# A change to a kernel

A Trainium2 kernel in Tile for eight cores. Each change is traced through the code before it is run; then its result is given, and at the end why.

## The inputs

From the reference program:

~~~python
D_MODEL = 1024
BATCH = 1
SEQ = 1024
DEPTH = 1
HEAD_DIM = 64
N_HEADS_DIL = 8
N_HEADS_FOX = 8
D_DIL = N_HEADS_DIL * HEAD_DIM
D_FOX = N_HEADS_FOX * HEAD_DIM
D_MIX = D_DIL + D_FOX
D_IN = 3 * D_DIL + 3 * D_FOX + N_HEADS_FOX
DILATED_BRANCHES = ((128, 1), (512, 4), (2048, 16))
SEG = 128
BLOCK_Q = 128
N_BUCKETS = 32
MAX_DISTANCE = 2048
N_GROUPS = 4
EXPERTS_PER_GROUP = 8
N_EXPERTS = N_GROUPS * EXPERTS_PER_GROUP
TOP_K_IN_GROUP = 2
D_EXPERT = 256
EPS = 1e-6
SCALE = HEAD_DIM ** -0.5
NEG_INF = -1e30
kernel_name = "hymba_dilated_fox_hmoe_layer"
_drawn_inputs = setup_float32
def setup_float32(seed: int = 0) -> dict:
    key = jax.random.key(0)
    ks = jax.random.split(key, 20)
    f32 = jnp.float32
    nrm = lambda k, shape, s: jax.random.normal(k, shape, f32) * s
    return {
        "x": nrm(ks[0], (BATCH, SEQ, D_MODEL), 1.0),
        "w_in": nrm(ks[1], (DEPTH, D_MODEL, D_IN), D_MODEL ** -0.5),
        "b_forget": 2.0 + nrm(ks[2], (DEPTH, N_HEADS_FOX), 0.5),
        "attn_norm": 1.0 + nrm(ks[3], (DEPTH, D_MODEL), 0.02),
        "out_norm_dil": 1.0 + nrm(ks[4], (DEPTH, D_DIL), 0.02),
        "out_norm_fox": 1.0 + nrm(ks[5], (DEPTH, D_FOX), 0.02),
        "w_out": nrm(ks[6], (DEPTH, D_MIX, D_MODEL), D_MIX ** -0.5),
        "ffn_norm": 1.0 + nrm(ks[7], (DEPTH, D_MODEL), 0.02),
        "w_router_group": nrm(ks[8], (DEPTH, D_MODEL, N_GROUPS), D_MODEL ** -0.5),
        "b_router_group": nrm(ks[9], (DEPTH, N_GROUPS), 0.01),
        "w_router_expert": nrm(ks[10], (DEPTH, D_MODEL, N_EXPERTS), D_MODEL ** -0.5),
        "b_router_expert": nrm(ks[11], (DEPTH, N_EXPERTS), 0.01),
        "w_expert_gate": nrm(ks[12], (DEPTH, N_EXPERTS, D_MODEL, D_EXPERT), D_MODEL ** -0.5),
        "w_expert_up": nrm(ks[13], (DEPTH, N_EXPERTS, D_MODEL, D_EXPERT), D_MODEL ** -0.5),
        "w_expert_down": nrm(ks[14], (DEPTH, N_EXPERTS, D_EXPERT, D_MODEL), D_EXPERT ** -0.5),
        "rel_bias": nrm(ks[15], (N_BUCKETS, N_HEADS_DIL), 0.5),
        "final_norm": 1.0 + nrm(ks[16], (D_MODEL,), 0.02),
    }
def setup_float32(seed=0):
    import zlib
    import numpy as np
    out = dict(_drawn_inputs(seed))
    spreads = {}
    factors = {'out_norm_dil': 3.134,
     'out_norm_fox': 3.173,
     'ffn_norm': 2.757,
     'b_router_group': 6.914,
     'b_router_expert': 4.002,
     'final_norm': 2.867}
    for name, (base, spread) in spreads.items():
        noise = np.random.default_rng([zlib.crc32(name.encode()), seed]).standard_normal(out[name].shape)
        drawn = base * np.exp(spread * noise) if base else spread * noise
        out[name] = __import__('jax').numpy.asarray(drawn.astype(out[name].dtype))
    for name, factor in factors.items():
        out[name] = (out[name] * factor).astype(out[name].dtype)
    return out
def setup_inputs():
    return {k: jnp.asarray(v).astype(jnp.bfloat16) for k, v in setup_float32(0).items()}
~~~

## The kernel

This version passes the check below. Parts that the changes do not touch are left out, as marked.

~~~python
import math
# ... lines 2 to 7 stand in the diff
ACT = mybir.ActivationFunctionType
AX = mybir.AxisListType
BF, F16, F32, U32 = dt.bfloat16, dt.float16, dt.float32, dt.uint32
ALL = ("core_a", "core_b", "hbm")
GROUPS = [list(range(8))]
DBG = None
def input_shard_spec():
    return {}
def _bucket_tables():
    d = np.arange(-127, 1025)
    dc = np.maximum(d, 1).astype(np.float32)
    large = 16 + (np.log(dc / np.float32(16)) / np.float32(math.log(2048 / 16)) * np.float32(16)).astype(np.int32)
    bucket = np.where(d < 16, np.maximum(d, 0), np.minimum(large, 31))
    onehot = np.zeros((32, 1152), np.float32)
    onehot[bucket, np.arange(1152)] = 1.0
    onehot[:, d < 0] = 0.0
    cnt = ((d <= 128).astype(int) + ((d % 4 == 0) & (d <= 512)) + (d % 16 == 0)).astype(np.float64)
    logc = np.where((d >= 0) & (cnt > 0), np.log(np.maximum(cnt, 1)), -1e30).astype(np.float32)
    return onehot, logc[None, :]
def kernel(tc, ins, outs):
    nc = tc.nc
    pid = nc.partition_id()
    V, A, G, PE, SP = nc.vector, nc.scalar, nc.gpsimd, nc.tensor, nc.sync
    bf = ml_dtypes.bfloat16
    def dbg(name, ap):
        if DBG is not None and name in DBG:
            SP.dma_start(out=DBG[name], in_=ap)
    onehot_np, logc_np = _bucket_tables()
    ident_np = np.eye(128, dtype=np.float32)
    ones_np = np.ones((128, 128), np.float32)
    striu_np = np.triu(ones_np, 1)
    mN_np = np.where(np.arange(128)[None, :] > np.arange(128)[:, None], -1e30, 0.0).astype(np.float32)
    iota_np = np.tile(np.arange(128, dtype=np.float32)[None, :], (128, 1))
    cbf_np = np.concatenate([ident_np, striu_np, ones_np, mN_np], axis=1).astype(bf)
# ... lines 42 to 48 stand in the diff
    lc_d = nc.inline_tensor(logc_np, name="lc")
    before_np = (np.arange(8)[None, :] < np.arange(8)[:, None]).astype(bf)
    before_d = nc.inline_tensor(before_np, name="before")
    cnt_np = np.concatenate([np.arange(33), np.ones(32)])[None, :].astype(np.float32)
    cnt_d = nc.inline_tensor(cnt_np, name="cnt")
    x_in = ins["x"]
    w_in = ins["w_in"]
    eps_c = 1e-6
    A.preload_act_table_set("natural_log_exp_and_others")
    with (
        tc.sbuf_pool(name="per", bufs=1) as per,
        tc.tile_pool(name="dram", bufs=1, space=bass.MemoryType.DRAM) as dram,
    ):
        def P(shape, dtype, name, bufs=1):
            return per.tile(shape, dtype, name=name, tag=name, bufs=bufs)
        patt = tc.sbuf_pool(name="patt", bufs=1, side="right")
        at = patt.__enter__()
        pa = tc.sbuf_pool(name="pa", bufs=1)
        a = pa.__enter__()
        def T(shape, dtype, name, bufs=1):
            return a.tile(shape, dtype, name=name, tag=name, bufs=bufs)
# ... lines 70 to 73 left out
        def load_w(eng, i, k0=0, k1=8):
            eng.dma_start(
                out=wraw[:, k0:k1, i * 64 : (i + 1) * 64],
                in_=w_in[0, k0 * 128 : k1 * 128, bass.ds(pid * 64 + offs[i], 64)].rearrange("(k p) c -> p k c", p=128),
            )
        def load_xT(hf, k0, nk):
            SP.dma_start_transpose(
# ... lines 81 to 84 left out
        ch = P([128, ch_np.shape[1]], F16, "ch")
# ... lines 86 to 90 left out
        with nc.allow_non_contiguous_dma(reason="small"):
            SP.dma_start(out=anb[:], in_=ins["attn_norm"][0, :].rearrange("(k p) -> p k", p=128))
        for i in range(4):
            load_w(A, i, 0, 4)
        load_xT(0, 0, 2)
        for i in range(4):
            load_w(SP, i, 4, 8)
        load_xT(0, 2, 2)
        load_xT(0, 4, 2)
        SP.dma_start(out=cbf[:], in_=cbf_d[:, :])
        load_xT(0, 6, 2)
        SP.dma_start(out=xo[:], in_=x_in[0, bass.ds(pid * 128, 128), :])
        load_xT(1, 0, 4)
        with nc.allow_non_contiguous_dma(reason="small"):
            SP.dma_start(out=rb[:], in_=ins["rel_bias"][:, bass.ds(pid, 1)])
        SP.dma_start(out=oh[:], in_=oh_d[:, :])
        SP.dma_start(out=lc[:], in_=lc_d[:, :])
        load_xT(1, 4, 4)
        load_w(SP, 4)
        load_w(SP, 5)
        with nc.allow_non_contiguous_dma(reason="small"):
            SP.dma_start(out=wraw[:, :, 384:385], in_=w_in[0, :, bass.ds(pid + 3072, 1)].rearrange("(k p) c -> p k c", p=128))
            SP.dma_start(out=bfo[:], in_=ins["b_forget"][0:1, bass.ds(pid, 1)].partition_broadcast(128))
        SP.dma_start(out=ch[:], in_=ch_d[:, :])
        ident, striu, onesb, mN = (cbf[:, i * 128 : (i + 1) * 128] for i in range(4))
# ... lines 116 to 121 stand in the diff
        NB = P([128, 1024], F32, "NB")
        rstd = P([128, 8, 1], F32, "rstd")
        rbc = P([128, 8, 128], F32, "rbc")
        osend = [P([128, 8, 64], F32, f"osend{h}") for h in range(2)]
        orecv = [P([128, 8, 64], F32, f"orecv{h}") for h in range(2)]
# ... lines 127 to 133 stand in the diff
        an = T([128, 8], F32, "an")
        V.tensor_copy(an[:], anb[:])
        def wprep(c0, c1, eng):
            for k in range(8):
                A.activation(out=whi[:, k, c0:c1], in_=wraw[:, k, c0:c1], func=ACT.Copy, scale=an[:, k : k + 1])
                eng.scalar_tensor_tensor(out=wlo[:, k, c0:c1], in0=wraw[:, k, c0:c1], scalar=an[:, k : k + 1], in1=whi[:, k, c0:c1], op0=ALU.mult, op1=ALU.subtract)
        rown = T([128, 2], F32, "rown")
# ... lines 141 to 146 left out
        G.memset(one4[:], 1.0)
# ... lines 148 to 150 left out
        psum = [
            tc.psum_pool(name="pss", bufs=4),
            tc.psum_pool(name="pspt", bufs=2),
            tc.psum_pool(name="pso", bufs=2),
        ]
        pss, pspt, pso = [p.__enter__() for p in psum]
# ... lines 157 to 160 left out
        def token_rstd():
            G.tensor_copy(identf[:], ident)
            junk = T([128, 1024], BF, "junk")
            A.activation(out=junk[:], in_=xo[:], func=ACT.Square, accum_out=rown[:, 0:1])
            V.tensor_scalar(out=rown[:, 1:2], in0=rown[:, 0:1], scalar1=1.0 / 1024, scalar2=eps_c, op0=ALU.mult, op1=ALU.add)
            G.tensor_tensor(out=rown[:, 1:2], in0=rown[:, 1:2], in1=nhalf[:, 0:1], op=ALU.pow)
            pr = bank(pso, "o")
            PE.matmul(pr[:, 0:128], rown[:, 1:2].broadcast_to([128, 128]), identf[:], start=True, stop=True)
            A.copy(rrow[:], pr[:, 0:128])
            with tc.collective(replica_groups=GROUPS, shared_outs=[rbc[:], rstd[:]], sems=2) as cc:
                i0 = cc.remote_dma_broadcast_einops(rbc[:], rrow[:], remote_sem=cc.sems[0], repeat="R p c -> S p R c")
                i1 = cc.remote_dma_broadcast_einops(rstd[:], rown[:, 1:2], remote_sem=cc.sems[1], repeat="R p c -> S p R c")
                cc.wait_inc(cc.sems[0], i0, acquire=[rbc[:]])
                cc.wait_inc(cc.sems[1], i1, acquire=[rstd[:]])
            V.scalar_tensor_tensor(out=ntriuf[:], in0=striu, scalar=-1.0, in1=ident, op0=ALU.mult, op1=ALU.subtract)
            G.memset(nonesf[:], -1.0)
        def qkproj(hf):
            sl = slice(hf * 512, (hf + 1) * 512)
            pp = [acc(), acc()]
            for k in range(8):
                for c in range(2):
                    for j, w in enumerate([whi, wlo]):
                        PE.matmul(pp[c][:], w[:, k, c * 128 : (c + 1) * 128], xT[:, k, sl], start=(k == 0 and j == 0), stop=(k == 7 and j == 1))
            return pp
        def qkout(hf, pp):
            sl = slice(hf * 512, (hf + 1) * 512)
            rb_ = rbc[:, hf * 4 : hf * 4 + 4].rearrange("p r c -> p (r c)")
            t32 = [T([128, 512], F32, f"t32{c}") for c in range(2)]
            for c in range(2):
                V.scalar_tensor_tensor(out=t32[c][:], in0=pp[c][:], scalar=0.125 if c == 0 else 1.0, in1=rb_, op0=ALU.mult, op1=ALU.mult)
            for c, H in enumerate([QH, KH]):
                A.copy(H[:, sl], t32[c][:])
            for c, (H, L) in enumerate([(QH, QL), (KH, KL)]):
                (V if hf == 0 else G).tensor_tensor(out=L[:, sl], in0=t32[c][:], in1=H[:, sl], op=ALU.subtract)
        def vproj(tp):
            ps = pspt.tile([128, 2, 256], F32, name="pt", tag="pt")
            for u in range(2):
                t = tp * 2 + u
                for k in range(8):
                    for j, w in enumerate([whi, wlo]):
                        PE.matmul(ps[:, u, 0:129], xT[:, k, t * 128 : (t + 1) * 128], w[:, k, 256:385], start=(k == 0 and j == 0), stop=(k == 7 and j == 1))
            return ps
        def vout(tp, ps):
            for u in range(2):
                t = tp * 2 + u
                A.activation(out=VR[:, t, :], in_=ps[:, u, 0:128], func=ACT.Copy, scale=rstd[:, t, 0:1])
# ... lines 207 to 210 left out
        def fgate(hf):
            sl = slice(hf * 4, hf * 4 + 4)
            z = zf[:, sl]
            V.tensor_scalar(out=z, in0=z, scalar1=bfo[:, 0:1], scalar2=None, op0=ALU.add)
            za = T([128, 4], F32, "za", bufs=2)
            V.scalar_tensor_tensor(out=za[:], in0=z, scalar=-1.0, in1=z, op0=ALU.mult, op1=ALU.max)
            yield
            A.activation(out=za[:], in_=za[:], func=ACT.Exp, scale=-1.0)
            A.activation(out=za[:], in_=za[:], func=ACT.Ln, bias=1.0)
# ... lines 220 to 224 left out
            PE.matmul(ts_, nonesf[:], lf[:, sl], start=True, stop=True)
            for tt in range(4):
                PE.matmul(pr[:, tt * 128 : (tt + 1) * 128], lf[:, hf * 4 + tt : hf * 4 + tt + 1].broadcast_to([128, 128]), ntriuf[:], start=True, stop=True)
            yield
            V.tensor_tensor_scan(out=inc[:, sl], data0=one4[:], data1=ts_, initial=0.0 if hf == 0 else inc[:, 3:4], op0=ALU.mult, op1=ALU.add)
            V.tensor_tensor(out=exc[:, sl], in0=inc[:, sl], in1=ts_, op=ALU.subtract)
            yield
            for tt in range(4):
                t = hf * 4 + tt
                A.activation(out=NB[:, t * 128 : (t + 1) * 128], in_=pr[:, tt * 128 : (tt + 1) * 128], func=ACT.Identity, bias=exc[:, t : t + 1])
            yield
        def biasvec():
            bvs = T([1, 1152], F32, "bvs")
            for c0 in range(0, 1152, 384):
                pb = bank(pso, "o")
                PE.matmul(pb[0:1, 0:384], rb[:], oh[:, c0 : c0 + 384], start=True, stop=True)
                V.tensor_tensor(out=bvs[:, c0 : c0 + 384], in0=pb[0:1, 0:384], in1=lc[:, c0 : c0 + 384], op=ALU.add)
            SP.dma_start(out=bv[:, :], in_=bvs[:])
            SP.dma_start(out=W[:], in_=bass.AP(bv.tensor, bv.offset, [[1, 128], [1, 1024]]))
# ... lines 244 to 267 left out
        def s_max(k, ci):
            for h, I in STEPS[k]:
# ... lines 270 to 276 left out
                V.tensor_tensor_reduce(
                    out=t_of[h, I][:, c0 : c0 + w], in0=bank_of[h, I, ci][:, 0:w], in1=b_, scale=-1.0,
                    scalar=3e38 if ci == 0 else md[:, h, I, 0:1], op0=ALU.add, op1=ALU.min,
                    accum_out=md[:, h, I, ci : ci + 1],
# ... lines 281 to 293 left out
        def p_pv(h, I):
            o = osum(h)
            for J in range(I + 1):
                for v_ in (VR, VL):
                    PE.matmul(o[:, I, :], ps_of[h, I][:, J, :], v_[:, J, h * 64 : (h + 1) * 64], start=(J == 0 and v_ is VR), stop=(J == I and v_ is VL))
        def p_norm(h, I):
            for sl in {2: [slice(0, 3)], 5: [slice(5, 8)], 3: [slice(3, 5)]}.get(I, []):
                V.reciprocal(out=rden[:, h, sl], in_=den[:, h, sl])
                V.tensor_tensor(out=osend[h][:, sl], in0=opsum[h][:, sl], in1=rden[:, h, sl].unsqueeze(2).broadcast_to([128, sl.stop - sl.start, 64]), op=ALU.mult)
# ... lines 303 to 332 left out
        for _ in range(14):
            fl = acc()
            PE.matmul(fl[:], fz[:, 0:128], fz[:], start=True, stop=True)
# ... lines 336 to 341 left out
        with nc.allow_non_contiguous_dma(reason="small"):
            SP.dma_start(out=g2b[:, 0], in_=ins["out_norm_dil"][0, :].rearrange("(k p) -> p k", p=128))
            SP.dma_start(out=g2b[:, 1], in_=ins["out_norm_fox"][0, :].rearrange("(k p) -> p k", p=128))
        G.tensor_copy(g2[:], g2b[:])
        fgb = P([128, 1024], BF, "fgb")
        SP.dma_start(out=fgb[:], in_=ins["ffn_norm"][0:1, :].partition_broadcast(128))
        ngb = P([128, 1024], BF, "ngb")
        SP.dma_start(out=ngb[:], in_=ins["final_norm"][:].unsqueeze(0).partition_broadcast(128))
        before = P([128, 8], BF, "before")
        SP.dma_start(out=before[:], in_=before_d[bass.ds(pid, 1), :].partition_broadcast(128))
        counts = P([1, 65], F32, "counts")
        SP.dma_start(out=counts[:], in_=cnt_d[:, :])
        iota32, one32 = counts[:, 0:33], counts[:, 33:65]
        brt = P([128, 36], BF, "brt")
        SP.dma_start(out=brt[:, 0:4], in_=ins["b_router_group"][0:1, :].partition_broadcast(128))
        SP.dma_start(out=brt[:, 4:36], in_=ins["b_router_expert"][0:1, :].partition_broadcast(128))
        wr = P([128, 8, 36], BF, "wr")
        fgc = P([128, 8], BF, "fgc")
        with nc.allow_non_contiguous_dma(reason="small"):
            SP.dma_start(out=wr[:, :, 0:4], in_=ins["w_router_group"][0].rearrange("(k p) c -> p k c", p=128))
            SP.dma_start(out=wr[:, :, 4:36], in_=ins["w_router_expert"][0].rearrange("(k p) c -> p k c", p=128))
            SP.dma_start(out=fgc[:], in_=ins["ffn_norm"][0, :].rearrange("(k p) -> p k", p=128))
        wrf = P([128, 8, 36], F32, "wrf")
        G.tensor_tensor(out=wrf[:], in0=wr[:], in1=fgc[:].unsqueeze(2).broadcast_to([128, 8, 36]), op=ALU.mult)
        zt = P([128, 1024], BF, "zt")
        G.memset(zt[:], 0.0)
        manual = tc.manual_schedule(engines={mybir.EngineType.PE, mybir.EngineType.DVE, mybir.EngineType.Activation})
        manual.__enter__()
# ... lines 370 to 377 left out
        G.tensor_copy(wo[0:1, 0, 0:1], KH[0:1, 0:1])
        SP.dma_start(out=wo[:], in_=ins["w_out"][0].rearrange("(k p) c -> p k c", p=128))
        wg = P([128, 4, 8, 256], BF, "wg")
        wu = P([128, 4, 8, 256], BF, "wu")
        wd = P([128, 4, 2, 1024], BF, "wd")
        for e in range(4):
            SP.dma_start(out=wg[:, e], in_=ins["w_expert_gate"][0, bass.ds(pid * 4 + e, 1)].rearrange("o (k p) c -> p (o k) c", p=128))
            SP.dma_start(out=wu[:, e], in_=ins["w_expert_up"][0, bass.ds(pid * 4 + e, 1)].rearrange("o (k p) c -> p (o k) c", p=128))
            SP.dma_start(out=wd[:, e], in_=ins["w_expert_down"][0, bass.ds(pid * 4 + e, 1)].rearrange("o (k p) c -> p (o k) c", p=128))
# ... lines 387 to 410 left out
        next(fg1)
        step(2)
        pa.__exit__(None, None, None)
        pb_ = tc.sbuf_pool(name="pb", bufs=1, reuse_waits="tile")
        b = pb_.__enter__()
        def B(shape, dtype, name, bufs=1):
# ... lines 417 to 423 stand in the diff
        for k in range(3, 9):
            step(k, lambda i: send_o(0) if i == 1 and k == 7 else send_o(1) if i == 2 and k == 8 else None)
        coll.__exit__(None, None, None)
        x1 = B([128, 1024], F32, "x1")
        x1a = B([128, 1024], F32, "x1a")
        ssq3 = B([128, 6], F32, "ssq3")
# ... lines 430 to 432 left out
        pos2 = B([128, 32, 2], F16, "pos2")
        vals = B([128, 8, 4, 3], F16, "vals")
# ... lines 435 to 439 left out
        if True:
            def osplit(h):
                of_ = orecv[h][:].rearrange("p r c -> p (r c)")
                for kk in range(0, 4, 2):
                    tp = tp3()
                    for k in range(kk, kk + 2):
                        PE.transpose(tp[:, k, :], of_[:, k * 128 : (k + 1) * 128], identf[:])
                    for k in range(kk, kk + 2):
                        A.activation(out=OH[h][0][:, k, :], in_=tp[:, k, :], func=ACT.Copy, scale=g2[:, h, k : k + 1])
                    for k in range(kk, kk + 2):
                        V.scalar_tensor_tensor(out=OH[h][1][:, k, :], in0=tp[:, k, :], scalar=g2[:, h, k : k + 1], in1=OH[h][0][:, k, :], op0=ALU.mult, op1=ALU.subtract)
            def onorm(h):
                junk3 = B([128, 8, 64], BF, "junk3", bufs=2)
                A.activation(out=junk3[:], in_=orecv[h][:], func=ACT.Square, accum_out=ssq3[:, h : h + 1])
                G.tensor_scalar(out=ssq3[:, h : h + 1], in0=ssq3[:, h : h + 1], scalar1=1.0 / 512, scalar2=eps_c, op0=ALU.mult, op1=ALU.add)
                G.tensor_tensor(out=rst3[:, h : h + 1], in0=ssq3[:, h : h + 1], in1=nhalf[:, 0:1], op=ALU.pow)
            def oproj(h, c, j):
                for k in range(4):
                    PE.matmul(yps[h][c][:], OH[h][j][:, k, :], wo[:, h * 4 + k, c * 512 : (c + 1) * 512], start=(j == 0 and k == 0), stop=(j == 1 and k == 3))
# ... lines 459 to 465 stand in the diff
            mall = B([128, 8, 32], BF, "mall")
            coll = tc.collective(replica_groups=GROUPS, shared_outs=[H2[:, :], msk[:], cwl[:], mall[:]], sems=6)
            cc = coll.__enter__()
            inch = []
            yps = [[acc(), acc()], [acc(), acc()]]
            osplit(0)
# ... lines 472 to 483 left out
            for c in range(2):
                cs = slice(c * 512, (c + 1) * 512)
                V.scalar_tensor_tensor(out=x1[:, cs], in0=yps[1][c][:], scalar=rst3[:, 1:2], in1=x1a[:, cs], op0=ALU.mult, op1=ALU.add)
                V.tensor_tensor(out=h2[c][:], in0=x1[:, cs], in1=fgb[:, cs], op=ALU.mult)
                inch.append(cc.remote_dma_broadcast_einops(H2[:, cs], h2[c][:], remote_sem=cc.sems[c], repeat="R p c -> S (R p) c"))
                junk4 = B([128, 512], BF, "junk4", bufs=2)
                tp = tp3()
                for k in range(4):
                    PE.transpose(tp[:, k, :], x1[:, (c * 4 + k) * 128 : (c * 4 + k + 1) * 128], identf[:])
                if c == 0:
                    oproj(1, 1, 1)
                A.activation(out=junk4[:], in_=x1[:, cs], func=ACT.Square, accum_out=ssq3[:, 2 + c : 3 + c])
                A.copy(x1T[:, c * 4 : c * 4 + 4], tp[:])
                if c == 0:
                    G.tensor_scalar(out=ssq3[:, 4:5], in0=ssq3[:, 2:3], scalar1=1.0 / 1024, scalar2=eps_c, op0=ALU.mult, op1=ALU.add)
            manual.__exit__(None, None, None)
            dbg("x1", x1[:])
            V.scalar_tensor_tensor(out=ssq3[:, 5:6], in0=ssq3[:, 3:4], scalar=1.0 / 1024, in1=ssq3[:, 4:5], op0=ALU.mult, op1=ALU.add)
            G.tensor_tensor(out=rst3[:, 2:3], in0=ssq3[:, 5:6], in1=nhalf[:, 0:1], op=ALU.pow)
            r3hl = B([128, 2], BF, "r3hl")
            G.tensor_copy(r3hl[:, 0:1], rst3[:, 2:3])
            G.tensor_tensor(out=r3hl[:, 1:2], in0=rst3[:, 2:3], in1=r3hl[:, 0:1], op=ALU.subtract)
            incr = cc.remote_dma_broadcast_einops(H2[:, 1024:1026], r3hl[:], remote_sem=cc.sems[4], repeat="R p c -> S (R p) c")
            pl = m3()
            for k in range(8):
                PE.matmul(pl[:, 0:36], x1T[:, k, :], wrf[:, k, :], start=(k == 0), stop=(k == 7))
            lg = B([128, 36], F32, "lg")
            V.scalar_tensor_tensor(out=lg[:], in0=pl[:, 0:36], scalar=rst3[:, 2:3], in1=brt[:], op0=ALU.mult, op1=ALU.add)
            dbg("lg", lg[:])
            sc = B([128, 16], F32, "sc")
            V.reduce_max(out=sc[:, 0:1], in_=lg[:, 0:4], axis=AX.X)
            V.tensor_scalar(out=sc[:, 1:2], in0=sc[:, 0:1], scalar1=-1.0, scalar2=None, op0=ALU.mult)
            ge = B([128, 4], F32, "ge")
            A.activation(out=ge[:], in_=lg[:, 0:4], func=ACT.Exp, bias=sc[:, 1:2], accum_out=sc[:, 2:3])
            pen = B([128, 4], F32, "pen")
            V.tensor_scalar(out=pen[:], in0=lg[:, 0:4], scalar1=sc[:, 0:1], scalar2=-1e30, op0=ALU.is_lt, op1=ALU.mult)
            sel = B([128, 4, 8], F32, "sel")
            V.tensor_tensor(out=sel[:], in0=lg[:, 4:36].rearrange("p (g e) -> p g e", g=4), in1=pen[:].unsqueeze(2).broadcast_to([128, 4, 8]), op=ALU.add)
# ... lines 522 to 524 left out
            smask = B([128, 32], BF, "smask")
            V.tensor_scalar(out=smask[:], in0=selv, scalar1=top[:, 1:2], scalar2=None, op0=ALU.is_ge)
            incm = cc.remote_dma_broadcast_einops(msk[:], smask[:], remote_sem=cc.sems[3], rearrange="R t (S e) -> S t R e")
            V.tensor_scalar(out=sc[:, 3:4], in0=top[:, 0:1], scalar1=-1.0, scalar2=None, op0=ALU.mult)
            ee = B([128, 32], F32, "ee")
            A.activation(out=ee[:], in_=selv, func=ACT.Exp, bias=sc[:, 3:4])
            warm = B([128, 1], F32, "warm")
            A.activation(out=warm[:], in_=ee[:, 0:1], func=ACT.Silu)
            cw = B([128, 32], F32, "cw")
            V.scalar_tensor_tensor(out=cw[:], in0=selv, scalar=top[:, 1:2], in1=ee[:], op0=ALU.is_ge, op1=ALU.mult, accum_out=sc[:, 4:5])
# ... lines 535 to 537 left out
            dbg("cw", cw[:])
            incc = cc.remote_dma_broadcast_einops(cwl[:], cw[:], remote_sem=cc.sems[2], rearrange="R t (S e) -> S t R e")
            inca = cc.remote_dma_broadcast_einops(mall[:], smask[:], remote_sem=cc.sems[5], repeat="R p e -> S p R e")
            cc.wait_inc(cc.sems[0], inch[0], acquire=[H2[:, 0:512]])
            cc.wait_inc(cc.sems[1], inch[1], acquire=[H2[:, 512:1024]])
            cc.wait_inc(cc.sems[4], incr, acquire=[H2[:, 1024:1026]])
            cc.wait_inc(cc.sems[3], incm, acquire=[msk[:]])
# ... lines 545 to 551 stand in the diff
            for t in range(7):
                PE.matmul(
# ... lines 554 to 575 stand in the diff
            xr = B([128, 4], F32, "xr")
            gi = [B([128, 1], U32, f"gi{e}") for e in range(4)]
            si = [B([128, 1], U32, f"si{e}") for e in range(4)]
            xg, ohs = [None] * 4, [None] * 4
            for e in range(4):
                oneh = ohs[e] = B([128, 8, 128], F16, f"oneh{e}")
                V.tensor_tensor(
                    out=oneh[:].rearrange("p t (a b) -> p t a b", b=2),
# ... lines 584 to 597 stand in the diff
                V.tensor_copy(idv[:].rearrange("p e v -> p (e v)"), pi[:, 0:12])
                V.tensor_scalar(out=ib[:], in0=idv[:, :, 1], scalar1=-1.0, scalar2=1.0, op0=ALU.mult, op1=ALU.add)
                V.scalar_tensor_tensor(out=ib[:], in0=ib[:], scalar=padrow[:, 0:1], in1=idv[:, :, 0], op0=ALU.mult, op1=ALU.add)
                for e in range(4):
                    V.tensor_copy(si[e][:], ib[:, e : e + 1])
# ... lines 603 to 615 stand in the diff
                nspill = B([1, 2], F32, "nspill")
                V.reduce_sum(out=nspill[:, 0:1], in_=flag[:], axis=AX.X)
                nsi = B([1, 1], mybir.dt.int32, "nsi")
                V.tensor_copy(nsi[:], nspill[:, 0:1])
                return ov, flag, nsi
            def xpose(e):
                V.tensor_tensor(out=xr[:, e : e + 1], in0=xg[e][:, 1024:1025], in1=xg[e][:, 1025:1026], op=ALU.add)
                V.tensor_scalar(out=xg[e][:, 0:1024], in0=xg[e][:, 0:1024], scalar1=xr[:, e : e + 1], scalar2=None, op0=ALU.mult)
                tp = ptx.tile([128, 8, 128], BF, name="tpx", tag="tpx")
                for k in range(8):
                    PE.transpose(tp[:, k, :], xg[e][:, k * 128 : (k + 1) * 128], ident)
                xgT = B([128, 8, 128], BF, "xgT", bufs=2)
                V.tensor_copy(xgT[:, 0:5], tp[:, 0:5])
# ... lines 629 to 635 stand in the diff
                    for q, wt in ((0, wg), (1, wu)):
                        for k in range(8):
                            PE.matmul(pg[:, q * 2 + c, :], wt[:, e, k, c * 128 : (c + 1) * 128], xgT[:, k, :], start=(k == 0), stop=(k == 7))
                    A.activation(out=sg[:, c], in_=pg[:, c, :], func=ACT.Silu)
                    V.tensor_tensor(out=he[:, c], in0=sg[:, c], in1=pg[:, 2 + c, :], op=ALU.mult)
                return he
            def down(e, he):
                ys = B([128, 1024], BF, "ys", bufs=2)
                for c in range(2):
                    yp = pyd.tile([128, 512], F32, name="yp", tag="yp")
                    for k in range(2):
                        PE.matmul(yp[:], he[:, k, :], wd[:, e, k, c * 512 : (c + 1) * 512], start=(k == 0), stop=(k == 1))
                    if c == 0:
                        A.activation(out=ys[:, 0:512], in_=yp[:], func=ACT.Copy, scale=idv[:, e, 2:3])
# ... lines 650 to 659 stand in the diff
                V.tensor_tensor(out=seq[:], in0=seq[:], in1=flag[:], op=ALU.mult)
                pick = B([1, 32, 32], F32, "pick")
                V.tensor_tensor(
                    out=pick[:], in0=seq[:].unsqueeze(1).broadcast_to([1, 32, 32]),
                    in1=iota32[:, 1:33].unsqueeze(2).broadcast_to([1, 32, 32]), op=ALU.is_equal,
                )
                V.tensor_tensor(out=pick[:], in0=pick[:], in1=iota32[:, 0:32].unsqueeze(1).broadcast_to([1, 32, 32]), op=ALU.mult)
                lst = B([1, 32], F32, "lst")
                V.reduce_sum(out=lst[:], in_=pick[:], axis=AX.X)
                lsti = B([1, 32], mybir.dt.int32, "lsti")
                V.tensor_copy(lsti[:], lst[:])
                cwo = B([128, 32], F32, "cwo")
                V.tensor_tensor(out=cwo[:], in0=cw[:], in1=ov[:], op=ALU.mult)
                hb = B([128, 1024], BF, "hb")
                V.scalar_tensor_tensor(out=hb[:], in0=x1[:], scalar=rst3[:, 2:3], in1=fgb[:], op0=ALU.mult, op1=ALU.mult)
                tp = ptx.tile([128, 8, 128], BF, name="tpx", tag="tpx")
                for k in range(8):
# ... lines 677 to 692 stand in the diff
                        for q, wt in ((0, sg_), (1, su_)):
                            for k in range(8):
                                PE.matmul(pg[:, q * 2 + c, :], wt[:, k, c * 128 : (c + 1) * 128], hT[:, k, :], start=(k == 0), stop=(k == 7))
                        A.activation(out=sg[:, c], in_=pg[:, c, :], func=ACT.Silu)
                        V.tensor_tensor(out=he[:, c], in0=sg[:, c], in1=pg[:, 2 + c, :], op=ALU.mult)
                    for c in range(2):
                        yp = pyd.tile([128, 512], F32, name="yp", tag="yp")
                        for k in range(2):
# ... lines 701 to 706 stand in the diff
                if e == 0:
                    for _ in range(4):
                        fl = pyd.tile([128, 512], F32, name="yp", tag="yp")
                        PE.matmul(fl[:], oneh[:, 0, :], oneh[:, 0:4, :], start=True, stop=True)
                    slots()
                if e == 2:
                    ov, flag, nsi = spill()
# ... lines 714 to 772 stand in the diff
~~~

## The check

Each version is built for the chip and then run in the instruction-level simulator with its race detector on. The run must end, and the outputs must be finite and agree with the reference within bounds. A version can fail by a data race, a semaphore race, a deadlock, NaN or inf, wrong values, a read of memory that it has not written, or a refusal by the build. The simulator fills memory that was never written with NaN and refuses most reads of bytes that still belong to an earlier tile. Tile gives a tile its slot at its first write; tiles of one tag take their slots in the order in which the code first writes them, while other ready work may be reordered; a deadlock over slots is found when the kernel is built.

## Change 1, to the kernel above

~~~diff
--- before.py
+++ after.py
@@ -2,6 +2,7 @@
 import numpy as np
 import ml_dtypes
 import concourse.bass as bass
+from concourse.libnrt import PhysicalAddress, get_dma_mask_from_physical, logical_to_physical_core_id
 from concourse import mybir
 dt = mybir.dt
 ALU = mybir.AluOpType
@@ -42,7 +43,9 @@
     vals_np = np.zeros((128, 8, 4, 3), np.float32)
     vals_np[..., 0] = (np.arange(8)[None, :] * 128 + np.arange(128)[:, None])[:, :, None]
     vals_np[..., 1] = 1.0
-    ch_np = np.concatenate([iota_np, vals_np.reshape(128, 96), ident_np], axis=1).astype(np.float16)
+    tile0_np = np.broadcast_to(np.repeat(np.arange(8) * 32, 4)[None, :], (128, 32))
+    row_np = (np.arange(128) % 32 + 256)[:, None]
+    ch_np = np.concatenate([iota_np, vals_np.reshape(128, 96), ident_np, tile0_np, row_np], axis=1).astype(np.float16)
     cbf_d = nc.inline_tensor(cbf_np, name="cbf")
     ch_d = nc.inline_tensor(ch_np, name="ch")
     oh_d = nc.inline_tensor(onehot_np.astype(bf), name="oh")
@@ -116,6 +119,7 @@
         identf, ntriuf, nonesf = (P([128, 128], F32, n) for n in ("identf", "ntriuf", "nonesf"))
         padrow = P([128, 1], F32, "padrow")
         iota, valsc, identh = ch[:, 0:128], ch[:, 128:224], ch[:, 224:352]
+        tile0, row32 = ch[:, 352:384], ch[:, 384:385]
         QH, QL, KH, KL = (P([128, 1024], BF, n) for n in ("QH", "QL", "KH", "KL"))
         VR, VL = P([128, 8, 128], F16, "VR"), P([128, 8, 128], F16, "VL")
         W = P([128, 1024], F32, "W")
@@ -127,7 +131,7 @@
         nhalf = P([128, 8], F32, "nhalf")
         G.memset(nhalf[:], -0.5)
         bv = dram.tile([1, 1152], F32, name="bv", tag="bv")
-        Y = dram.tile([1152, 1024], BF, name="Y", tag="Y")
+        Y = [dram.tile([384, 1024], BF, name=f"Y{e}", tag=f"Y{e}") for e in range(4)]
         H2 = dram.tile([1024, 1026], BF, name="H2", tag="H2")
         whi = T([128, 8, 385], BF, "whi")
         wlo = T([128, 8, 385], BF, "wlo")
@@ -417,7 +421,7 @@
             return b.tile(shape, dtype, name=name, tag=name, bufs=bufs)
         coll = tc.collective(replica_groups=GROUPS, shared_outs=[orecv[0][:], orecv[1][:]], sems=2)
         cc = coll.__enter__()
-        V.tensor_scalar(out=padrow[:], in0=valsc[:, 0:1], scalar1=1024.0, scalar2=None, op0=ALU.add)
+        V.tensor_scalar(out=padrow[:], in0=valsc[:, 0:1], scalar1=256.0, scalar2=None, op0=ALU.add)
         def send_o(h):
             inc_ = cc.remote_dma_broadcast_einops(orecv[h][:], osend[h][:], remote_sem=cc.sems[h], rearrange="R p S c -> S p R c")
             cc.wait_inc(cc.sems[h], inc_, acquire=[orecv[h][:]])
@@ -459,7 +463,8 @@
             def resid(c):
                 cs = slice(c * 512, (c + 1) * 512)
                 V.scalar_tensor_tensor(out=x1a[:, cs], in0=yps[0][c][:], scalar=rst3[:, 0:1], in1=xo[:, cs], op0=ALU.mult, op1=ALU.add)
-            SP.dma_start(out=Y[:, :].rearrange("(b p) c -> p b c", p=128), in_=zt[:].unsqueeze(1).broadcast_to([128, 9, 1024]))
+            for e in range(4):
+                SP.dma_start(out=Y[e][0:256, :].rearrange("(b p) c -> p b c", p=128), in_=zt[:].unsqueeze(1).broadcast_to([128, 2, 1024]))
             h2 = [B([128, 512], BF, f"h2{c}") for c in range(2)]
             msk = B([128, 8, 4], BF, "msk")
             cwl = B([128, 8, 4], F32, "cwl")
@@ -545,7 +550,6 @@
             cc.wait_inc(cc.sems[2], incc, acquire=[cwl[:]])
             cc.wait_inc(cc.sems[5], inca, acquire=[mall[:]])
             coll.__exit__(None, None, None)
-            G.tensor_copy(vals[:].rearrange("p t e v -> p (t e v)"), valsc)
             pp = m3()
             mflat = msk[:].rearrange("p t e -> p (t e)")
             PE.matmul(pp[:, 0:32], striu, mflat, start=True, stop=False)
@@ -554,22 +558,24 @@
                     pp[:, 4 * (t + 1) : 32].rearrange("p (t e) -> p t e", e=4), onesb,
                     msk[:, t, :].unsqueeze(1).broadcast_to([128, 7 - t, 4]), start=False, stop=(t == 6),
                 )
+            PE.matmul(pp[:, 32:64], striu, mflat, start=True, stop=True)
             V.scalar_tensor_tensor(out=pos[:], in0=mflat, scalar=-2048.0, in1=pp[:, 0:32], op0=ALU.mult, op1=ALU.add)
+            pq = B([128, 32], F16, "pq")
+            V.tensor_copy(pq[:], pp[:, 32:64])
             V.tensor_scalar(
                 out=pos2[:].rearrange("p (e t) b -> p t e b", e=4), in0=pos[:].rearrange("p (t e) -> p t e", e=4).unsqueeze(3).broadcast_to([128, 8, 4, 2]),
                 scalar1=2048.0, scalar2=None, op0=ALU.add,
             )
-            V.tensor_copy(vals[:, :, :, 2], cwl[:])
         for p in reversed(psum):
             p.__exit__(None, None, None)
         patt.__exit__(None, None, None)
         pc_ = tc.sbuf_pool(name="pc", bufs=1, reuse_waits="tile")
         b = pc_.__enter__()
         with (
-            tc.psum_pool(name="pid", bufs=1) as pidp,
             tc.psum_pool(name="ptx", bufs=2) as ptx,
             tc.psum_pool(name="pgu", bufs=2) as pgu,
-            tc.psum_pool(name="pyd", bufs=3) as pyd,
+            tc.psum_pool(name="pyd", bufs=2) as pyd,
+            tc.psum_pool(name="pz", bufs=1) as pz,
         ):
             idv = B([128, 4, 3], F32, "idv")
             ib = B([128, 4], F32, "ib")
@@ -584,14 +590,19 @@
                     in0=iota.rearrange("p (a b) -> p a b", b=2).unsqueeze(1).broadcast_to([128, 8, 64, 2]),
                     in1=pos2[:, e * 8 : e * 8 + 8].unsqueeze(2).broadcast_to([128, 8, 64, 2]), op=ALU.is_equal,
                 )
-                pi = pidp.tile([128, 512], F32, name="pi", tag="pi")
+                pi = pgu.tile([128, 512], F32, name="pi", tag="pg")
                 for t in range(8):
                     PE.matmul(pi[:, 0:1], oneh[:, t, :], valsc.rearrange("p (t e v) -> p t e v", t=8, e=4)[:, t, e, 0:1], start=(t == 0), stop=(t == 7))
                 V.tensor_copy(gi[e][:], pi[:, 0:1])
                 xg[e] = B([128, 1026], BF, f"xg{e}")
                 G.indirect_dma_start(out=xg[e][:], out_offset=None, in_=H2[:, :], in_offset=bass.IndirectOffsetOnAxis(ap=gi[e][:, 0:1], axis=0))
             def slots():
-                pi = pidp.tile([128, 512], F32, name="pi", tag="pi")
+                V.tensor_copy(vals[:, :, :, 2], cwl[:])
+                q_ = pq[:].rearrange("p (t e) -> p t e", e=4)
+                V.tensor_scalar(out=vals[:, :, :, 1], in0=q_, scalar1=31.5, scalar2=None, op0=ALU.is_lt)
+                V.tensor_tensor(out=pq[:], in0=pq[:], in1=tile0, op=ALU.add)
+                V.tensor_tensor(out=vals[:, :, :, 0], in0=q_, in1=vals[:, :, :, 1], op=ALU.mult)
+                pi = pgu.tile([128, 512], F32, name="pi", tag="pg")
                 for e in range(4):
                     for t in range(8):
                         PE.matmul(pi[:, e * 3 : e * 3 + 3], ohs[e][:, t, :], vals[:, t, e, :], start=(t == 0), stop=(t == 7))
@@ -603,13 +614,16 @@
             def spill():
                 mw = B([128, 8, 32], BF, "mw")
                 G.tensor_tensor(out=mw[:], in0=mall[:], in1=before[:].unsqueeze(2).broadcast_to([128, 8, 32]), op=ALU.mult)
-                po = pidp.tile([128, 512], F32, name="pi", tag="pi")
+                po = pgu.tile([128, 512], F32, name="pi", tag="pg")
                 PE.matmul(po[:, 0:32], striu, smask[:], start=True, stop=False)
                 for t in range(8):
                     PE.matmul(po[:, 0:32], onesb, mw[:, t, :], start=False, stop=(t == 7))
+                PE.matmul(po[:, 32:64], striu, smask[:], start=True, stop=True)
                 ov = B([128, 32], BF, "ov")
-                V.scalar_tensor_tensor(out=ov[:], in0=po[:, 0:32], scalar=127.5, in1=smask[:], op0=ALU.is_gt, op1=ALU.mult)
-                pn = pidp.tile([128, 512], F32, name="pi", tag="pi")
+                V.tensor_scalar(out=ov[:], in0=po[:, 0:32], scalar1=127.5, scalar2=None, op0=ALU.is_gt)
+                V.scalar_tensor_tensor(out=ov[:], in0=po[:, 32:64], scalar=31.5, in1=ov[:], op0=ALU.is_gt, op1=ALU.max)
+                V.tensor_tensor(out=ov[:], in0=ov[:], in1=smask[:], op=ALU.mult)
+                pn = pgu.tile([128, 512], F32, name="pi", tag="pg")
                 PE.matmul(pn[0:1, 0:32], onesb[:, 0:1], ov[:], start=True, stop=True)
                 flag = B([1, 32], F32, "flag")
                 V.tensor_scalar(out=flag[:], in0=pn[0:1, 0:32], scalar1=1.0, scalar2=None, op0=ALU.min)
@@ -629,7 +643,7 @@
                 A.copy(xgT[:, 5:8], tp[:, 5:8])
                 return xgT
             def gateup(e, xgT):
-                pg = pgu.tile([128, 4, 128], F32, name="pg", tag="pg")
+                pg = pgu.tile([128, 512], F32, name="pg", tag="pg")[:].rearrange("p (a b) -> p a b", b=128)
                 sg = B([128, 2, 128], F32, "sg", bufs=2)
                 he = B([128, 2, 128], BF, "he", bufs=2)
                 for c in range(2):
@@ -650,10 +664,23 @@
                     else:
                         V.tensor_scalar(out=ys[:, 512:1024], in0=yp[:], scalar1=idv[:, e, 2:3], scalar2=None, op0=ALU.mult)
                 G.indirect_dma_start(
-                    out=Y[:, :], out_offset=bass.IndirectOffsetOnAxis(ap=si[e][:, 0:1], axis=0), in_=ys[:], in_offset=None,
-                    compute_op=ALU.add, oob_is_err=True,
+                    out=Y[e][:, :], out_offset=bass.IndirectOffsetOnAxis(ap=si[e][:, 0:1], axis=0), in_=ys[:], in_offset=None, oob_is_err=True,
                 )
+                i_ = cc.remote_dma_broadcast_einops(yr[e][:], Y[e][0:256, :], remote_sem=cc.sems[e], rearrange="R (S q) (j c) -> S (j q) R c", sizes={"j": 4})
+                cc.wait_inc(cc.sems[e], i_, acquire=[yr[e][:]])
                 return ys
+            def route(e):
+                for h in range(2):
+                    rp = pyd.tile([128, 512], F32, name="yp", tag="yp")
+                    for R in range(4):
+                        x_ = (h * 4 + R) * 4 + e
+                        PE.matmul(rp[:, R * 128 : (R + 1) * 128], smask[:, x_ : x_ + 1].broadcast_to([128, 128]), sdiag[:], start=True, stop=True)
+                    V.tensor_scalar(out=ohT[e][:, h * 4 : h * 4 + 4].rearrange("p r t -> p (r t)"), in0=rp[:], scalar1=row32f[:, 0:1], scalar2=None, op0=ALU.is_equal)
+            def combine(e):
+                for R in range(8):
+                    for j in range(4):
+                        r = slice(32 * j, 32 * j + 32)
+                        PE.matmul(z[j // 2][:, (j % 2) * 256 : (j % 2) * 256 + 256], ohT[e][r, R, :], yr[e][r, R, :], start=False, stop=(e == 3 and R == 7))
             def spilled(cnt, ov, flag):
                 seq = B([1, 32], F32, "seq")
                 V.tensor_tensor_scan(out=seq[:], data0=one32, data1=flag[:], initial=0.0, op0=ALU.mult, op1=ALU.add)
@@ -677,16 +704,15 @@
                     PE.transpose(tp[:, k, :], hb[:, k * 128 : (k + 1) * 128], ident)
                 hT = B([128, 8, 128], BF, "hT")
                 V.tensor_copy(hT[:], tp[:])
-                sg_, su_ = B([128, 8, 256], BF, "sgw"), B([128, 8, 256], BF, "suw")
-                sd_ = B([128, 2, 1024], BF, "sdw")
+                sg_, su_, sd_ = wg[:, 0], wu[:, 0], wd[:, 0]
                 with tc.For_i(0, cnt, 1) as i:
                     ex = nc.values_load(lsti[0:1, bass.ds(i, 1)], min_val=0, max_val=31)
-                    SP.dma_start(out=sg_[:], in_=ins["w_expert_gate"][0, bass.ds(ex, 1)].rearrange("o (k p) c -> p (o k) c", p=128))
-                    SP.dma_start(out=su_[:], in_=ins["w_expert_up"][0, bass.ds(ex, 1)].rearrange("o (k p) c -> p (o k) c", p=128))
-                    SP.dma_start(out=sd_[:], in_=ins["w_expert_down"][0, bass.ds(ex, 1)].rearrange("o (k p) c -> p (o k) c", p=128))
+                    SP.dma_start(out=sg_, in_=ins["w_expert_gate"][0, bass.ds(ex, 1)].rearrange("o (k p) c -> p (o k) c", p=128))
+                    SP.dma_start(out=su_, in_=ins["w_expert_up"][0, bass.ds(ex, 1)].rearrange("o (k p) c -> p (o k) c", p=128))
+                    SP.dma_start(out=sd_, in_=ins["w_expert_down"][0, bass.ds(ex, 1)].rearrange("o (k p) c -> p (o k) c", p=128))
                     wcol = B([128, 1], F32, "wcol")
                     V.tensor_copy(wcol[:], cwo[:, bass.ds(ex, 1)])
-                    pg = pgu.tile([128, 4, 128], F32, name="pg", tag="pg")
+                    pg = pgu.tile([128, 512], F32, name="pg", tag="pg")[:].rearrange("p (a b) -> p a b", b=128)
                     sg = B([128, 2, 128], F32, "ssg")
                     he = B([128, 2, 128], BF, "she")
                     for c in range(2):
@@ -701,6 +727,20 @@
                             PE.matmul(yp[:], he[:, k, :], sd_[:, k, c * 512 : (c + 1) * 512], start=(k == 0), stop=(k == 1))
                         cs = slice(c * 512, (c + 1) * 512)
                         V.scalar_tensor_tensor(out=x1[:, cs], in0=yp[:], scalar=wcol[:, 0:1], in1=x1[:, cs], op0=ALU.mult, op1=ALU.add)
+            yr = [B([128, 8, 256], BF, f"yr{e}") for e in range(4)]
+            ohT = [B([128, 8, 128], BF, f"ohT{e}") for e in range(4)]
+            sdiag = B([128, 128], BF, "sdiag")
+            row32f = B([128, 1], F32, "row32f")
+            V.scalar_tensor_tensor(out=sdiag[:], in0=ident, scalar=256.0, in1=striu, op0=ALU.mult, op1=ALU.add)
+            V.tensor_copy(row32f[:], row32)
+            fin = B([128, 8, 1024], BF, "fin")
+            x2 = B([128, 1024], F32, "x2")
+            of = B([128, 1024], BF, "of")
+            ssq5 = B([128, 4], F32, "ssq5")
+            r5 = B([128, 1], F32, "r5")
+            z = [pz.tile([128, 512], F32, name=f"z{h}", tag=f"z{h}") for h in range(2)]
+            coll = tc.collective(replica_groups=GROUPS, shared_outs=[t_[:] for t_ in yr] + [fin[:]], sems=8)
+            cc = coll.__enter__()
             hprev = None
             for e in range(4):
                 xt_ = xpose(e)
@@ -714,59 +754,49 @@
                 he = gateup(e, xt_)
                 if hprev is not None:
                     down(e - 1, hprev)
+                route(e)
                 hprev = he
             lasty = down(3, hprev)
-            for _ in range(18):
+            for h in range(2):
+                PE.matmul(z[h][:], zt[:, 0:128], zt[:, 0:512], start=True, stop=False)
+            for e in range(3):
+                combine(e)
+            for _ in range(6):
                 fl = pyd.tile([128, 512], F32, name="yp", tag="yp")
                 PE.matmul(fl[:], lasty[:, 0:128], lasty[:, 0:512], start=True, stop=True)
-            NQ, QW = 4, 256
-            yr = [B([128, 8, QW], BF, f"yr{c}") for c in range(NQ)]
-            every = [B([128, 8, QW], BF, f"every{c}") for c in range(NQ)]
-            rall = B([128, 8, 1], F32, "rall")
-            x2 = B([128, 1024], F32, "x2")
-            ssq5 = B([128, 8], F32, "ssq5")
-            r5 = B([128, 1], F32, "r5")
-            coll = tc.collective(replica_groups=GROUPS, shared_outs=[t_[:] for t_ in yr + every] + [rall[:]], sems=2 * NQ + 1)
-            cc = coll.__enter__()
-            for c in range(NQ):
-                y0 = c * QW
-                i_ = cc.remote_dma_broadcast_einops(yr[c][:], Y[0:1024, y0 : y0 + QW], remote_sem=cc.sems[c], rearrange="R (S p) c -> S p R c")
-                cc.wait_inc(cc.sems[c], i_, acquire=[yr[c][:]])
             cnt = nc.values_load(nsi[0:1, 0:1], min_val=0, max_val=32)
             with tc.If(cnt > 0):
                 spilled(cnt, ov, flag)
-        with tc.psum_pool(name="pz", bufs=1) as pz:
-            def ag(c):
-                i_ = cc.remote_dma_broadcast_einops(every[c][:], of[c][:], remote_sem=cc.sems[NQ + c], repeat="R p c -> S p R c")
-                cc.wait_inc(cc.sems[NQ + c], i_, acquire=[every[c][:]])
-            of = [B([128, QW], BF, f"of{c}") for c in range(NQ)]
-            for c in range(NQ):
-                cs = slice(c * QW, (c + 1) * QW)
-                zp = pz.tile([128, 512], F32, name=f"zp{c}", tag=f"zp{c}")
-                for R in range(8):
-                    PE.matmul(zp[:, 0:QW], ident, yr[c][:, R, :], start=(R == 0), stop=(R == 7))
-                V.tensor_tensor(out=x2[:, cs], in0=zp[:, 0:QW], in1=x1[:, cs], op=ALU.add)
-                V.tensor_tensor(out=of[c][:], in0=x2[:, cs], in1=ngb[:, cs], op=ALU.mult)
-                junk5 = B([128, QW], BF, "junk5", bufs=2)
+            combine(3)
+            for c in range(2):
+                cs = slice(c * 512, (c + 1) * 512)
+                V.tensor_tensor(out=x2[:, cs], in0=z[c][:], in1=x1[:, cs], op=ALU.add)
+                junk5 = B([128, 512], BF, "junk5", bufs=2)
                 A.activation(out=junk5[:], in_=x2[:, cs], func=ACT.Square, accum_out=ssq5[:, c : c + 1])
-                if c == 0:
-                    V.tensor_scalar(out=ssq5[:, 4:5], in0=ssq5[:, 0:1], scalar1=1.0 / 1024, scalar2=eps_c, op0=ALU.mult, op1=ALU.add)
-                else:
-                    V.scalar_tensor_tensor(out=ssq5[:, 4 + c : 5 + c], in0=ssq5[:, c : c + 1], scalar=1.0 / 1024, in1=ssq5[:, 3 + c : 4 + c], op0=ALU.mult, op1=ALU.add)
-                if c < NQ - 1:
-                    ag(c)
-            G.tensor_tensor(out=r5[:], in0=ssq5[:, 7:8], in1=nhalf[:, 0:1], op=ALU.pow)
-            ir = cc.remote_dma_broadcast_einops(rall[:], r5[:], remote_sem=cc.sems[2 * NQ], repeat="R p f -> S p R f")
-            cc.wait_inc(cc.sems[2 * NQ], ir, acquire=[rall[:]])
-            ag(NQ - 1)
+            V.tensor_scalar(out=ssq5[:, 2:3], in0=ssq5[:, 0:1], scalar1=1.0 / 1024, scalar2=eps_c, op0=ALU.mult, op1=ALU.add)
+            V.scalar_tensor_tensor(out=ssq5[:, 3:4], in0=ssq5[:, 1:2], scalar=1.0 / 1024, in1=ssq5[:, 2:3], op0=ALU.mult, op1=ALU.add)
+            G.tensor_tensor(out=r5[:], in0=ssq5[:, 3:4], in1=nhalf[:, 0:1], op=ALU.pow)
+            for c in range(4):
+                cs = slice(c * 256, (c + 1) * 256)
+                V.scalar_tensor_tensor(out=of[:, cs], in0=x2[:, cs], scalar=r5[:, 0:1], in1=ngb[:, cs], op0=ALU.mult, op1=ALU.mult)
             out_v = outs[0][0].rearrange("(r p) c -> p r c", p=128)
-            for c in range(NQ):
-                for R in range(8):
-                    if R >= 5:
-                        A.activation(out=every[c][:, R, :], in_=every[c][:, R, :], func=ACT.Copy, scale=rall[:, R, 0:1])
-                    else:
-                        V.tensor_scalar(out=every[c][:, R, :], in0=every[c][:, R, :], scalar1=rall[:, R, 0:1], scalar2=None, op0=ALU.mult)
-                SP.dma_start(out=out_v[:, :, c * QW : (c + 1) * QW], in_=every[c][:])
+            for arm in tc.SwitchCoreId([mybir.EngineType.Pool, mybir.EngineType.SP]):
+                rank = arm.logical % 8
+                to = logical_to_physical_core_id(arm.logical - rank, arm.node_id_4, trn_type="TRN2")
+                to_pa = PhysicalAddress.from_phys(to, node_id=arm.node_id_4)
+                free = get_dma_mask_from_physical(int(arm) % 128, to)
+                queues = [q for q in range(16) if free >> q & 1][:8]
+                for c in range(4):
+                    cs = slice(c * 256, (c + 1) * 256)
+                    cc.remote_dma(
+                        fin[:, rank, cs], of[:, cs], remote_sem=cc.sems[4 + c], pid=to_pa.pnc, routing_id=to_pa.rid,
+                        dma_engine_mask=sum(1 << q for q in queues),
+                    )
+                if rank == 0:
+                    for c in range(4):
+                        cs = slice(c * 256, (c + 1) * 256)
+                        cc.wait_inc(cc.sems[4 + c], 64, acquire=[fin[:, :, cs]])
+                        SP.dma_start(out=out_v[:, :, cs], in_=fin[:, :, cs])
             coll.__exit__(None, None, None)
         pc_.__exit__(None, None, None)
         pb_.__exit__(None, None, None)
~~~

### Trace

1. Hunks in order.
- Import of three address helpers.
- `ch` gains 33 columns: `tile0_np` and `row_np`.
- `tile0` and `row32` become views of `ch`.
- `Y` becomes four DRAM tiles of 384 rows.
- `padrow` base goes from 1024 to 256.
- Zeroing covers `Y[e][0:256]`.
- The `vals` copies leave the router; `pp[:, 32:64]` and `pq` are added.
- Pools become ptx 2, pgu 2, pyd 2, pz 1; `pi`, `po` and `pn` move to tag "pg".
- `slots` builds `vals`.
- `spill` gains a second test.
- `gateup` takes a reshaped view.
- `down` scatters plainly, then sends to `yr[e]`.
- `route` and `combine` are new.
- The spill loop borrows `wg[:, 0]`, `wu[:, 0]` and `wd[:, 0]`.
- A collective with 8 semaphores opens before the experts.
- The ending gathers to rank 0 through `SwitchCoreId`.

2. Constant columns. 128 + 96 + 128 = 352, so `tile0` at 352:384 and `row32` at 384:385 match the concatenation. `tile0[t*4+e]` is 32t; `row32[p]` is p % 32 + 256. `ch` is sized by `ch_np.shape[1]`, and all values are exact in fp16.

3. Does `PE.matmul(pp[:, 32:64], striu, mflat, start=True, stop=True)` damage `pp[:, 0:32]`? The Trainium skill's page on PSUM says `first_mm` clears bits, not data, over the bank. The group in 0:32 has issued its last matmul (`stop=(t == 6)` at t = 6), and nothing accumulates there later, so its sums stay. The same holds for `po[:, 32:64]`, issued after t = 7. The definition of `m3` is left out, so the width of `pp` is not visible.

4. Slot values. `vals[..., 1]` is taken from `pq` before `tile0` is added; `q_` is a view of `pq`, so `vals[..., 0]` reads q + 32t. The largest valid row is 224 + 31 = 255. All three channels of `vals` are written before the matmul in `slots`. An empty slot gives validity 0 and row 256 + p; a token with q of 32 or more does the same. Rows are therefore distinct inside one scatter and end at 383, inside the 384 rows. Dropping `compute_op` loses nothing, because each expert now has its own `Y[e]`, written by one scatter in which no row repeats, and `combine` sums the four.

5. Are unzeroed pad rows read? The send takes only `Y[e][0:256, :]`, and `for e in range(4)` zeroes exactly those, 2 blocks of 128. That question is closed.

6. Spill. `ov` is (global position > 127.5) max (local position > 31.5), times `smask`. A token without a slot leaves its row at zero, or has no row at all, and is computed by the spill loop. No vector instruction has more than one PSUM input.

7. Send. "R (S q) (j c) -> S (j q) R c" with j = 4 gives q = 32 and c = 256; the destination is [128, 8, 256], as allocated. Destination S takes rows 32S..32S+31, its own token tile; partitions 32j..32j+31 hold columns 256j onward.

8. Do the waits in `down` form a cycle across cores? Every core issues its send for e before its own `wait_inc` on `cc.sems[e]`, in the order e = 0, 1, 2, 3, with one semaphore each. No send for e needs a later receive, so no cycle appears.

9. `route`. `sdiag` is 256 on the diagonal and 1 above it, so `rp[m, n]` is 256*mask[n] plus the count of earlier chosen tokens. Equality with 256 + m % 32 selects the right row in each of the four partition blocks. `x_ = (h * 4 + R) * 4 + e` runs e, 4 + e, ..., 28 + e, matching core R's expert e. Per call there are two `rp` tiles on the two-slot tag "yp", each drained by a vector instruction.

10. PSUM space. One `tpx` tile is 8 × 128 × 2 = 2048 bytes, one bank. 2 + 2 + 2 + z0 + z1 = 8 banks, which fits. In SBUF, `fin` replaces `every` at 16 KiB, and `ohT` at 8 KiB stands against 12 KiB of removed spill weights, so growth is not the danger.

11. `combine`, by hand. First `PE.matmul(z[h][:], zt[:, 0:128], zt[:, 0:512], start=True, stop=False)` sets every bit of both banks to a zero sum, so the later `start=False` matmuls add. For e = 0, R = 0:
- j = 0: operands on partitions 0:32, output z[0][:, 0:256].
- j = 1: operands on partitions 32:64, output z[0][:, 256:512].
- j = 2: operands on 64:96, output z[1][:, 0:256].
- j = 3: operands on 96:128, output z[1][:, 256:512].

The next trip, R = 1, returns to partitions 0:32 and z[0]. A middle trip, e = 1 and R = 4, has the same pattern, and so does the last, e = 3 and R = 7.

12. Does anything keep j = 0 and j = 1 apart? They are neighbours on the tensor engine, with K = 32 each and different row groups 0 and 32. The Trainium skill's page on TensorE says matmuls in distinct row groups run concurrently, starting about 4 ns apart, while 256 columns take over 100 ns. Both write all 128 partitions of the bank of z[0]. The PSUM page says different row tiles may not access one PSUM bank at the same time, that software must synchronise them, and that disjoint columns still collide: error at four or more fp32 columns. Here there are 256.

13. Could the schedule close it? Tile gives two tensor-engine instructions queue order only, which does not separate row tiles; the remedy named for it is one PSUM tile per row tile. `z[j // 2]` puts two row tiles in one PSUM tile, and no wait stands between the matmuls. The conflict occurs on every trip, first at `combine(0)`.

14. The ending. Each core sends four column blocks on eight queues to rank 0; 8 senders × 8 is 64, as `wait_inc(cc.sems[4 + c], 64, ...)` expects. `of[:, cs]` is written before its send. Only rank 0 writes `out_v`; which core's output is compared is not shown.

15. Borrowed weights. `sg_ = wg[:, 0]` is rewritten after `gateup(0)` and `down(0)` in code order, and nothing later uses expert 0's weights.

16. Weighing. Indices, slot rows, bits and bank counts agree. What remains is the pair of row tiles sharing a bank in `combine`, unordered on every run. The forecast is a PSUM bank conflict between tensor-engine writes, reported as a race. The remaining doubt is whether the simulator models row-tile concurrency.

Verdict before the run: it fails with a data race (chance of passing: 36 in 100).

### Result

The version failed with a data race.

~~~text
concourse.bass_interp.WorkerRaceCondition: Worker process crashed during simulation: 2 (exit code 1), 3 (exit code 1), 4 (exit code 1), 5 (exit code 1), 6 (exit code 1), 7 (exit code 1), 8 (exit code 1)
Worker 2 raised bass_rust.PsumBankConflict: PSUM bank conflict (core 1): PE WRITE(z0_1366) and the earlier PE WRITE(z0_1366) both use PSUM bank 6, partitions 0-31, and nothing orders them: the earlier instruction is PE instruction #1703 and engine PE is only synchronized with PE instructions through #1689. PSUM collision: two Tensor Engine matmuls from different row tiles (stationary operands at SBUF partitions 0 and 32, tiling mode 32x128) write the same PSUM bank quadrant (partitions 0-127 and 0-127) without ordering. The PE array runs different row tiles of one tiling mode concurrently; on  [cut]
Prior Instruction I-1765 :  PE Matmult wait:S[DMAHOSTGEN2_88]>=64 out=[dt.float32@z0_1366_set:[[512, 128], [1, 256]]] in=[dt.bfloat16@yr0_1349_set:[[2048, 32], [1, 256]], dt.bfloat16@ohT0_1353_set:[[1024, 32], [1, 128]]] start_tensor_calc=False stop_tensor_calc=False tile_size=(32, 128) tile_position=(0, 0) ldweights=False  layer=timed_kernel
Current Instruction I-1766 :  PE Matmult out=[dt.float32@z0_1366_set+256:[[512, 128], [1, 256]]] in=[dt.bfloat16@yr0_1349_set+65536:[[2048, 32], [1, 256]], dt.bfloat16@ohT0_1353_set+32768:[[1024, 32], [1, 128]]] start_tensor_calc=False stop_tensor_calc=False tile_size=(32, 128) tile_position=(32, 0) ldweights=False  layer=timed_kernel
Prior Instruction Traceback:
File "kernel.py", line 763, in kernel
combine(e)
File "kernel.py", line 683, in combine
PE.matmul(z[j // 2][:, (j % 2) * 256 : (j % 2) * 256 + 256], ohT[e][r, R, :], yr[e][r, R, :], start=False, stop=(e == 3 and R == 7))
~~~

## Trying a fix

Steps 11 to 13 already found this fault. Instructions I-1765 and I-1766 are j = 0 and j = 1 of the first trip, row tiles 0 and 32, both writing `z0_1366` in bank 6. The repair tried here gives each of the four row tiles a bank of its own.

~~~diff
--- before.py
+++ after.py
@@ -573,6 +573,6 @@
         b = pc_.__enter__()
         with (
-            tc.psum_pool(name="ptx", bufs=2) as ptx,
-            tc.psum_pool(name="pgu", bufs=2) as pgu,
+            tc.psum_pool(name="ptx", bufs=1) as ptx,
+            tc.psum_pool(name="pgu", bufs=1) as pgu,
             tc.psum_pool(name="pyd", bufs=2) as pyd,
             tc.psum_pool(name="pz", bufs=1) as pz,
@@ -681,5 +681,5 @@
                     for j in range(4):
                         r = slice(32 * j, 32 * j + 32)
-                        PE.matmul(z[j // 2][:, (j % 2) * 256 : (j % 2) * 256 + 256], ohT[e][r, R, :], yr[e][r, R, :], start=False, stop=(e == 3 and R == 7))
+                        PE.matmul(z[j][:, 0:256], ohT[e][r, R, :], yr[e][r, R, :], start=False, stop=(e == 3 and R == 7))
             def spilled(cnt, ov, flag):
                 seq = B([1, 32], F32, "seq")
@@ -739,5 +739,5 @@
             ssq5 = B([128, 4], F32, "ssq5")
             r5 = B([128, 1], F32, "r5")
-            z = [pz.tile([128, 512], F32, name=f"z{h}", tag=f"z{h}") for h in range(2)]
+            z = [pz.tile([128, 512], F32, name=f"z{j}", tag=f"z{j}") for j in range(4)]
             coll = tc.collective(replica_groups=GROUPS, shared_outs=[t_[:] for t_ in yr] + [fin[:]], sems=8)
             cc = coll.__enter__()
@@ -758,6 +758,6 @@
                 hprev = he
             lasty = down(3, hprev)
-            for h in range(2):
-                PE.matmul(z[h][:], zt[:, 0:128], zt[:, 0:512], start=True, stop=False)
+            for j in range(4):
+                PE.matmul(z[j][:, 0:256], zt[:, 0:128], zt[:, 0:256], start=True, stop=False)
             for e in range(3):
                 combine(e)
@@ -771,5 +771,7 @@
             for c in range(2):
                 cs = slice(c * 512, (c + 1) * 512)
-                V.tensor_tensor(out=x2[:, cs], in0=z[c][:], in1=x1[:, cs], op=ALU.add)
+                for j in range(2 * c, 2 * c + 2):
+                    js = slice(j * 256, (j + 1) * 256)
+                    V.tensor_tensor(out=x2[:, js], in0=z[j][:, 0:256], in1=x1[:, js], op=ALU.add)
                 junk5 = B([128, 512], BF, "junk5", bufs=2)
                 A.activation(out=junk5[:], in_=x2[:, cs], func=ACT.Square, accum_out=ssq5[:, c : c + 1])
~~~

Row tile j now writes only `z[j]`, so concurrent row tiles never meet in a bank. The banks total 1 + 1 + 2 + 4 = 8. The single "tpx" and "pg" slots bring a deadlock risk, but each printed tile is drained before the next of its tag is needed. The larger doubt is the scatters and sends of `Y[e]`, and the code that the first fault hid, the gather to rank 0 in the switch arms. Chance of passing: 77 in 100.

The patched version passed the check.

The run confirms that one bank per row tile clears the conflict and that single "tpx" and "pg" slots cause no deadlock in the build; the patched version was not run on a chip. The patch cures the fault and keeps the whole change. It gives up the second slot of "tpx" and "pg", so two such tiles no longer overlap. Four banks are one repair and not the only one: waits between row tiles that share a bank would also separate them.

## Why change 1 failed

The deciding rule is in the Trainium skill's page on PSUM: different row tiles may not access one bank at the same time, and software must keep them apart. Before the change the ending summed with `ident` over all 128 partitions, one row tile, so queue order was enough.

A chip would be harmed: the page records error 1004 at four or more fp32 columns per matmul, and here there are 256 (this kernel itself: not run).

The trace in hindsight. The forecast was right. Step 12 decided it, with steps 11 and 13.

Step 8 speaks of the `wait_inc` calls as waits that stand in `down`. By default `wait_inc` executes nothing itself; this core's later accesses of `yr[e]` wait. The order of the calls in step 8 and the absence of a cycle still hold.

The result settles the doubt in step 16: the simulator does model row-tile concurrency. The patched version passed, so the slot values, the bank count and the 64 increments brought no further failure. The width of `pp` in step 3 rested on the left-out `m3`, and which core's output is compared was not shown.

To carry over. When a change slices the contraction partitions of matmuls into 32- or 64-row pieces, check that pieces of one tiling mode on different row tiles that write the same partition quadrants write different PSUM banks or have a wait or an explicit drain between them; disjoint columns of one bank and queue order do not separate them.
